# Paired expert-up products: operand layouts with high and low parts side by side, result stores moved to the sync queue, and fewer unpaired chunks

A Trainium2 kernel in raw Bass, reviewed for correctness before it was run.

## The reference

~~~python
import jax, jax.numpy as jnp
from jax import lax
import numpy as np
D_MODEL = 2048
BATCH = 1
SEQ = 512
DEPTH = 1
MEM_LEN = 256
EPS = 1e-6
HG_HEADS = 6
HG_DK = 128
HG_DV = 128
HG_WIDTH = HG_HEADS * HG_DK
HG_CHUNK = 64
DIL_GROUPS = ((128, 1), (512, 4), (2048, 16))
DIL_HEADS_PER_GROUP = 4
DIL_HEADS = DIL_HEADS_PER_GROUP * len(DIL_GROUPS)
DIL_HEAD_DIM = 64
DIL_WIDTH = DIL_HEADS * DIL_HEAD_DIM
DIL_QBLOCK = 128
ALIBI_MAX = 8.0
MEM_HEADS = 4
MEM_HEAD_DIM = 128
MEM_WIDTH = MEM_HEADS * MEM_HEAD_DIM
N_BRANCH = 3
MIX_WIDTH = HG_WIDTH + DIL_WIDTH + MEM_WIDTH
N_IN = 5 * HG_WIDTH + 3 * DIL_WIDTH + MEM_WIDTH + N_BRANCH * D_MODEL
PEER_HEADS = 8
PEER_NKEYS = 128
PEER_N_EXPERTS = PEER_NKEYS * PEER_NKEYS
PEER_HALF = 128
PEER_QDIM = 2 * PEER_HALF
PEER_TOPK = 16
PEER_TBLOCK = 64
kernel_name = "hybrid_hgrn2_dilated_mem_peer_encoder"
def rmsnorm(x, g):
    xf = x.astype(jnp.float32)
    y = xf * lax.rsqrt(jnp.mean(xf * xf, axis=-1, keepdims=True) + EPS)
    return (y * g.astype(jnp.float32)).astype(x.dtype)
def hgrn2_scan(q, k, v, logf):
    B, H, S, dk = q.shape
    dv = v.shape[-1]
    n = S // HG_CHUNK
    def chunks(t):
        return jnp.moveaxis(t.reshape(B, H, n, HG_CHUNK, t.shape[-1]), 2, 0)
    mask = jnp.tril(jnp.ones((HG_CHUNK, HG_CHUNK), dtype=bool))[:, :, None]
    def step(state, inp):
        qc, kc, vc, lf = inp
        b = jnp.cumsum(lf, axis=2)
        o_inter = jnp.einsum('bhtc,bhcv->bhtv', qc * jnp.exp(b), state)
        diff = b[:, :, :, None, :] - b[:, :, None, :, :]
        decay = jnp.exp(jnp.where(mask, diff, -jnp.inf))
        a = jnp.einsum('bhtsc,bhsc->bhts', qc[:, :, :, None, :] * decay, kc)
        o_intra = jnp.einsum('bhts,bhsv->bhtv', a, vc)
        b_last = b[:, :, -1:, :]
        new_state = jnp.exp(b_last[:, :, 0, :])[..., None] * state + jnp.einsum(
            'bhsc,bhsv->bhcv', kc * jnp.exp(b_last - b), vc)
        return new_state, o_inter + o_intra
    init = jnp.zeros((B, H, dk, dv), jnp.float32)
    _, ys = lax.scan(step, init, (chunks(q), chunks(k), chunks(v), chunks(logf)))
    return jnp.moveaxis(ys, 0, 2).reshape(B, H, S, dv)
def dilated_group_attn(q, k, v, slopes, dilation, n_side):
    B, Hg, S, hd = q.shape
    offs = jnp.arange(-n_side, n_side + 1) * dilation
    bias = -slopes[:, None] * jnp.abs(offs).astype(jnp.float32)[None, :]
    scale = hd ** -0.5
    def block(i):
        start = i * DIL_QBLOCK
        qb = lax.dynamic_slice_in_dim(q, start, DIL_QBLOCK, axis=2)
        pos = start + jnp.arange(DIL_QBLOCK)
        idx = pos[:, None] + offs[None, :]
        valid = (idx >= 0) & (idx < S)
        idxc = jnp.clip(idx, 0, S - 1)
        kb = k[:, :, idxc]
        vb = v[:, :, idxc]
        s = jnp.einsum('bhqd,bhqkd->bhqk', qb, kb).astype(jnp.float32) * scale + bias[None, :, None, :]
        s = jnp.where(valid[None, None], s, -1e30)
        lse = jax.nn.logsumexp(s, axis=-1)
        p = jnp.exp(s - lse[..., None]).astype(v.dtype)
        o = jnp.einsum('bhqk,bhqkd->bhqd', p, vb)
        return o, lse
    o, lse = lax.map(block, jnp.arange(S // DIL_QBLOCK))
    o = jnp.moveaxis(o, 0, 2).reshape(B, Hg, S, hd)
    lse = jnp.moveaxis(lse, 0, 2).reshape(B, Hg, S)
    return o, lse
def token_mixer(h, mem_n, w_in, b_gate, lb_f, lb_b, g_hg, w_mem_kv, w_up, w_out):
    B, S, D = h.shape
    f32 = jnp.float32
    sizes = [HG_WIDTH] * 5 + [DIL_WIDTH] * 3 + [MEM_WIDTH] + [D_MODEL] * N_BRANCH
    cuts = np.cumsum(sizes)[:-1].tolist()
    proj = h @ w_in
    (hq, hi, hff, hfb, hgate, dq, dk, dv, mq, gate_cols) = (
        *jnp.split(proj, cuts[:9], axis=-1)[:9], proj[..., cuts[8]:])
    def heads(t, nh, d):
        return t.reshape(B, S, nh, d).transpose(0, 2, 1, 3)
    def forget(z, lb):
        f = lb + (1.0 - lb) * jax.nn.sigmoid(z.astype(f32))
        return heads(1.0 - f, HG_HEADS, HG_DK), heads(jnp.log(f), HG_HEADS, HG_DK)
    q_hg = heads(hq.astype(f32), HG_HEADS, HG_DK)
    v_hg = heads(hi.astype(f32), HG_HEADS, HG_DV)
    k_f, logf_f = forget(hff, lb_f)
    k_b, logf_b = forget(hfb, lb_b)
    o_fwd = hgrn2_scan(q_hg, k_f, v_hg, logf_f)
    flip = lambda t: jnp.flip(t, axis=2)
    o_bwd = flip(hgrn2_scan(flip(q_hg), flip(k_b), flip(v_hg), flip(logf_b)))
    o_hg = o_fwd + o_bwd
    o_hg = o_hg * lax.rsqrt(jnp.mean(o_hg * o_hg, axis=-1, keepdims=True) + EPS) * g_hg.astype(f32)
    o_hg = o_hg.transpose(0, 2, 1, 3).reshape(B, S, HG_WIDTH)
    o_hg = (o_hg * jax.nn.silu(hgate.astype(f32))).astype(h.dtype)
    dq = heads(dq, DIL_HEADS, DIL_HEAD_DIM)
    dk = heads(dk, DIL_HEADS, DIL_HEAD_DIM)
    dv = heads(dv, DIL_HEADS, DIL_HEAD_DIM)
    slopes = jnp.exp2(-ALIBI_MAX * jnp.arange(1, DIL_HEADS + 1, dtype=f32) / DIL_HEADS)
    outs, lses = [], []
    for gi, (window, dil) in enumerate(DIL_GROUPS):
        sl = slice(gi * DIL_HEADS_PER_GROUP, (gi + 1) * DIL_HEADS_PER_GROUP)
        n_side = (window // 2) // dil
        o_g, lse_g = dilated_group_attn(dq[:, sl], dk[:, sl], dv[:, sl], slopes[sl], dil, n_side)
        outs.append(o_g)
        lses.append(lse_g)
    alpha = jax.nn.softmax(jnp.stack(lses, axis=0), axis=0)
    o_dil = jnp.concatenate(
        [alpha[gi][..., None].astype(h.dtype) * outs[gi] for gi in range(len(DIL_GROUPS))], axis=1)
    o_dil = o_dil.transpose(0, 2, 1, 3).reshape(B, S, DIL_WIDTH)
    q_m = heads(mq, MEM_HEADS, MEM_HEAD_DIM)
    kv = mem_n @ w_mem_kv
    M = kv.shape[1]
    k_m = kv[..., :MEM_WIDTH].reshape(B, M, MEM_HEADS, MEM_HEAD_DIM).transpose(0, 2, 1, 3)
    v_m = kv[..., MEM_WIDTH:].reshape(B, M, MEM_HEADS, MEM_HEAD_DIM).transpose(0, 2, 1, 3)
    s_m = jnp.einsum('bhqd,bhkd->bhqk', q_m, k_m).astype(f32) * (MEM_HEAD_DIM ** -0.5)
    p_m = jax.nn.softmax(s_m, axis=-1).astype(v_m.dtype)
    o_mem = jnp.einsum('bhqk,bhkd->bhqd', p_m, v_m).transpose(0, 2, 1, 3).reshape(B, S, MEM_WIDTH)
    gates = jax.nn.sigmoid((gate_cols + b_gate).astype(f32)).reshape(B, S, N_BRANCH, D).astype(h.dtype)
    w_up_hg, w_up_dil, w_up_mem = jnp.split(w_up, [HG_WIDTH, HG_WIDTH + DIL_WIDTH], axis=0)
    merged = (gates[:, :, 0] * (o_hg @ w_up_hg)
              + gates[:, :, 1] * (o_dil @ w_up_dil)
              + gates[:, :, 2] * (o_mem @ w_up_mem))
    return merged @ w_out
def peer_ffn(h, w_q, sub_keys, expert_u, expert_v):
    B, S, D = h.shape
    T = B * S
    xt = h.reshape(T, D)
    q = (xt @ w_q).reshape(T, PEER_HEADS, 2, PEER_HALF)
    s = jnp.einsum('thpc,pnc->thpn', q, sub_keys).astype(jnp.float32)
    top_s, top_i = lax.top_k(s, PEER_TOPK)
    cand_s = top_s[:, :, 0, :, None] + top_s[:, :, 1, None, :]
    cand_i = top_i[:, :, 0, :, None] * PEER_NKEYS + top_i[:, :, 1, None, :]
    kk = PEER_TOPK * PEER_TOPK
    best_s, best_pos = lax.top_k(cand_s.reshape(T, PEER_HEADS, kk), PEER_TOPK)
    expert_idx = jnp.take_along_axis(cand_i.reshape(T, PEER_HEADS, kk), best_pos, axis=-1)
    gate = jax.nn.softmax(best_s, axis=-1).astype(h.dtype)
    nb = T // PEER_TBLOCK
    n_sel = PEER_HEADS * PEER_TOPK
    xb = xt.reshape(nb, PEER_TBLOCK, D)
    ib = expert_idx.reshape(nb, PEER_TBLOCK, n_sel)
    gb = gate.reshape(nb, PEER_TBLOCK, n_sel)
    def block(args):
        xs, idx, g = args
        u_sel = expert_u[idx]
        a = jnp.einsum('tkd,td->tk', u_sel, xs)
        hid = jax.nn.gelu(a, approximate=False) * g
        return jnp.einsum('tk,tkd->td', hid, expert_v[idx])
    out = lax.map(block, (xb, ib, gb))
    return out.reshape(B, S, D)
def setup_inputs(seed: int = 0) -> dict:
    key = jax.random.key(seed)
    ks = jax.random.split(key, 20)
    f32 = jnp.float32
    def nrm(k, shape, scale):
        return jax.random.normal(k, shape, f32) * scale
    D = D_MODEL
    return {
        "x": nrm(ks[0], (BATCH, SEQ, D), 1.0),
        "mem": nrm(ks[1], (BATCH, MEM_LEN, D), 1.0),
        "g_mix": 1.0 + nrm(ks[2], (DEPTH, D), 0.02),
        "w_in": nrm(ks[3], (DEPTH, D, N_IN), D ** -0.5),
        "b_gate": nrm(ks[4], (DEPTH, N_BRANCH * D), 0.02),
        "lb_fwd_logits": nrm(ks[5], (DEPTH + 1, HG_WIDTH), 0.1),
        "lb_bwd_logits": nrm(ks[6], (DEPTH + 1, HG_WIDTH), 0.1),
        "g_hgrn": 1.0 + nrm(ks[7], (DEPTH, HG_DV), 0.02),
        "w_mem_kv": nrm(ks[8], (DEPTH, D, 2 * MEM_WIDTH), D ** -0.5),
        "g_mem": 1.0 + nrm(ks[9], (DEPTH, D), 0.02),
        "w_up": nrm(ks[10], (DEPTH, MIX_WIDTH, D), MIX_WIDTH ** -0.5),
        "w_out": nrm(ks[11], (DEPTH, D, D), D ** -0.5),
        "g_ffn": 1.0 + nrm(ks[12], (DEPTH, D), 0.02),
        "w_peer_q": nrm(ks[13], (DEPTH, D, PEER_HEADS * PEER_QDIM), D ** -0.5),
        "peer_sub_keys": nrm(ks[14], (DEPTH, 2, PEER_NKEYS, PEER_HALF), PEER_HALF ** -0.5),
        "peer_u": nrm(ks[15], (DEPTH, PEER_N_EXPERTS, D), D ** -0.5),
        "peer_v": nrm(ks[16], (DEPTH, PEER_N_EXPERTS, D), 0.5),
        "g_final": 1.0 + nrm(ks[17], (D,), 0.02),
    }
def reference(x, mem, g_mix, w_in, b_gate, lb_fwd_logits, lb_bwd_logits, g_hgrn, w_mem_kv, g_mem,
              w_up, w_out, g_ffn, w_peer_q, peer_sub_keys, peer_u, peer_v, g_final):
    lb_f_all = jnp.cumsum(jax.nn.softmax(lb_fwd_logits.astype(jnp.float32), axis=0), axis=0)
    lb_b_all = jnp.cumsum(jax.nn.softmax(lb_bwd_logits.astype(jnp.float32), axis=0), axis=0)
    for l in range(DEPTH):
        h = rmsnorm(x, g_mix[l])
        mem_n = rmsnorm(mem, g_mem[l])
        x = x + token_mixer(h, mem_n, w_in[l], b_gate[l], lb_f_all[l], lb_b_all[l], g_hgrn[l],
                            w_mem_kv[l], w_up[l], w_out[l])
        x = x + peer_ffn(rmsnorm(x, g_ffn[l]), w_peer_q[l], peer_sub_keys[l], peer_u[l], peer_v[l])
    return rmsnorm(x, g_final)
_drawn_inputs = setup_inputs
def setup_inputs(seed=0):
    import zlib
    import numpy as np
    out = dict(_drawn_inputs(seed))
    spreads = {}
    factors = {'b_gate': 5.08, 'g_hgrn': 14.327, 'g_mem': 7.655, 'g_final': 7.988, 'g_ffn': 3.147}
    for name, (base, spread) in spreads.items():
        noise = np.random.default_rng([zlib.crc32(name.encode()), seed]).standard_normal(out[name].shape)
        drawn = base * np.exp(spread * noise) if base else spread * noise
        out[name] = __import__('jax').numpy.asarray(drawn.astype(out[name].dtype))
    for name, factor in factors.items():
        out[name] = (out[name] * factor).astype(out[name].dtype)
    return out
~~~

## The kernel before

This version passed the check below.

Parts that the change does not touch are left out, as marked.

~~~python
from contextlib import ExitStack
import concourse.bass as bass
from concourse import mybir
ALU = mybir.AluOpType
ACT = mybir.ActivationFunctionType
F32 = mybir.dt.float32
F32R = mybir.dt.float32r
U32 = mybir.dt.uint32
I32 = mybir.dt.int32
AX_X = mybir.AxisListType.X
P = 128
D = 2048
KT = D // P
T = 512
TT = T // P
MEM = 256
MT = MEM // P
EPS = 1e-6
HG = 6
DIL_G = 3
DIL_S = 2
MH = 4
PH = 8
TOPK = 16
NK = 128
LEVELS = [64, 32, 16, 8, 4, 2, 1]
HT = 8
HW = HT * P
DMW = T + 3 * P
NEG = -3.0e38
N_KV = 2 * MH
N_MQ = MH
N_DIL = 3 * DIL_G
N_MEM_GATES = 4
N_DIL_GATES = 4
N_D = N_DIL + N_DIL_GATES
N_HGC = 5
N_HG_GATES = 6
N_H = N_HGC + N_HG_GATES
N_GATE = 3 * KT
C_MQ = N_KV
C_MG = C_MQ + N_MQ
C_D = C_MG + N_MEM_GATES
C_H = C_D + DIL_S * N_D
C_UP = C_H + HG * N_H
C_OUT = C_UP + KT
C_PQ = C_OUT + KT
C_U = C_PQ + 2 * PH
C_V = C_U + NK
HALVES = 2 * (C_V + NK)
U_1, U_2 = 14, 8
TD = T - P
EXTRA = 32
TV = TD - EXTRA
E_GROUPS = P // EXTRA
E_SLOTS = P // E_GROUPS
E_BLOCK = E_SLOTS // 2
TURNS = EXTRA * KT // P
TURN_K = KT // TURNS
DVE_LOWS = 3
TG = TD // P
NE = NK * NK
HID_BLOCK = 16
ROW_BUFS = 3
ROW_LAG = 4
N_INDEX = 16
PAIRS_FROM = U_1 + U_2 + 2
PAIRS = (NK - PAIRS_FROM) // 2
SEVEN = ["11", "s1", "s2", "12", "s3", "s4", "22"]
PAIR_BANKS = [(2, 0, 1, 3), (6, 4, 5, 7)]
TH = T // 2
assert PAIRS % 4 == 0 and 2 * PAIRS_FROM % 4 == 0
assert N_MEM_GATES + DIL_S * N_DIL_GATES + HG * N_HG_GATES == N_GATE
DILATIONS = (1, 4, 16)
REACH = 64
C_ID, C_ONE, C_DM = 0, P, 2 * P
C_SCAN = C_DM + 3 * DMW
C_IOTA = C_SCAN + TT * (P + 1)
C_IO16 = C_IOTA + P
C_SL = C_IO16 + TOPK
NCONST = C_SL + 12
P_MIX, P_MEM, P_FFN, P_FIN = 0, KT, 2 * KT, 3 * KT
P_BG = 4 * KT
P_LBF = P_BG + N_GATE
P_LBB = P_LBF + 2 * HG
P_HG = P_LBB + 2 * HG
NPRM = P_HG + 1
class Steps:
# ... lines 89 to 93 left out
    def done(self, instruction, name):
        assert self.names[self.next % self.n] == name, (self.names[self.next % self.n], name)
        self.next += 1
        instruction.then_inc(self.sem, 1)
    def at(self, name, it=0):
        return it * self.n + (self.base + self.where[name])
    def wait(self, eng, name, it=0):
        eng.wait_ge(self.sem, self.at(name, it))
    def wait_iterations(self, eng, it):
        eng.wait_ge(self.sem, it * self.n + self.base)
# ... lines 104 to 127 left out
PREPARED_AT = [0, 2, 3, 5, 6, 8, 9, 11]
PREPARED_FIRST = [1, 3, 4, 6, 7, 9, 10, 12]
FIRST_PRODUCT_BANK = [0, 1, 2, 3, 1, 2, 3, 1]
FIRST_DVE_LOWS = [5, 7, 9, 11]
VALUE_BANK = [0, 1, 2] * 5 + [1]
# ... lines 133 to 152 left out
GATHERS = gathers_at()
def rows_added_at(q):
    return [e for what, e in GATHERS.get(q - ROW_LAG, []) if what == "row"]
T_READY = [8, 10, 12]
SCATTERS = [(tt, TOPK * h + k) for h in range(PH) for tt in range(TG) for k in range(TOPK)]
def key_tiles(g, tt):
    return (0, TT) if g == 0 else (tt, tt + 1)
TRIPLES = [(tt, a) for tt in range(TT) for a in range(2)]
# ... lines 161 to 194 left out
def topk_names():
    dve = ["cp"]
    for w, s in ((0, "ma"), (1, "ia"), (None, "mr"), (2, "mb"), (3, "ib")):
        dve += [f"wait{w}"] * (w is not None) + [f"{s}{x}{p}" for x in range(TT) for p in range(2)]
    dve += ["if", "cand"]
    for w, s in ((4, "Ma"), (5, "Ia"), (None, "Mr"), (6, "Mb"), (7, "Ib")):
        dve += [f"wait{w}"] * (w is not None) + [f"{s}{x}" for x in range(TT)]
    return dve + ["sub", "hi", "lo", "hif", "lof", "eq0", "pr0", "out0", "eq1", "pr1", "out1"]
def encoder_block_kernel(nc, x_t, mem_t, const, level_mask, params, sub_keys_t,
                         w_kv, w_in, w_up, w_out, w_pq, w_u, w_v, out_t):
    ctx = ExitStack()
    with ctx:
        def sb(name, shape, dt=F32):
            return ctx.enter_context(nc.sbuf_tensor(name, shape, dt))
        def sem(name):
            return ctx.enter_context(nc.semaphore(name))
        def dram(name, shape):
            return nc.dram_tensor(name, shape, F32, kind="Internal").ap()
# ... lines 213 to 233 left out
        WA = 15400
# ... lines 235 to 242 left out
        psum = ctx.enter_context(nc.psum_tensor("banks", [P, 8, T], F32))
# ... lines 244 to 325 left out
        UP = ["bg", "m1", "m2", "m3", "a1", "a2"]
# ... lines 327 to 344 left out
        def norm_bank(r):
            return bank[7 - r % 2]
        def carve(at, *shape):
            n = 1
            for k in shape:
# ... lines 350 to 357 left out
        class Area:
            def __init__(self, at=0):
                self.at = at
            def __call__(self, *shape):
# ... lines 362 to 437 left out
        phi = tab[:, 384:448].bitcast(U32).rearrange("p (a b) -> p a b", a=TT)
        plo = tab[:, 448:512].bitcast(U32).rearrange("p (a b) -> p a b", a=TT)
        phif = tab[:, 512:576].rearrange("p (a b) -> p a b", a=TT)
        plof = tab[:, 576:640].rearrange("p (a b) -> p a b", a=TT)
        bsum = tab[:, 768:800]
        brcp = tab[:, 800:832]
        skt = tab[:, 1024:1024 + 2 * NK].rearrange("p (a b) -> p a b", a=2)
        eg = qpt
        y = carve(0, KT, T)
        a = Area(2 * T)
        operand_t, summed_t = {}, {}
        for n in ("t2", "t1", "t4"):
            operand_t[n] = nc.alloc_sbuf_tensor_at(f"{n}_split", [P, 2, HT, TH], F32R, offset=arena_at + 4 * a.at)
            summed_t[n] = [a(HT, TH) for _ in range(2)]
        c22_parts = carve(a.at + TG * T, 2, TH)
        sums = {n: v.rearrange("p a b -> p (a b)").rearrange("p (k e) -> p k e", e=P) for n, v in
                (("s2", early_a[:]), ("s1", early_b[:, 0:2]), ("s3", early_b[:, 4:6]))}
        sums["s4"] = sums["s2"]
        t3_parts = [tab[:, 0:4 * TH].rearrange("p (k t) -> p k t", k=4),
                    early_b[:, 2:4].rearrange("p a b -> p (a b)").rearrange("p (k t) -> p k t", k=4)]
        shared_parts = cst[:, C_SCAN:C_SCAN + 2 * TH].rearrange("p (z t) -> p z t", z=2)
        quads = eg.rearrange("p a b -> p (a b)").rearrange("p (h c t) -> p c h t", h=2, c=2)
        a = Area(2 * T)
        yv = a(KT, T)
        rows = a(ROW_BUFS, D)
        gsb = early_b[:].rearrange("p a b -> p (a b)").rearrange("p (r j t) -> p r j t", r=2, j=4)
# ... lines 464 to 508 left out
        def _(sp):
            def stream(w, first):
                skip = 4 if first == 0 else 0
                for s in range(skip):
                    sp.dma_start(raw[s][:], w[s]).then_inc(w_loaded[s], 16)
                with sp.Fori(skip // 4, w.shape[0] // 4) as i:
                    for s in range(4):
                        sp.wait_ge(w_lo_made, 4 * i + (first + s - 3))
# ... lines 517 to 521 left out
                    s = n % 4
                    sp.wait_ge(w_lo_made, first + n - 3)
                    sp.dma_start(raw[s][:], w[n]).then_inc(w_loaded[s], 16)
                    if w is w_in and n in range(24, 40):
                        sp.wait_ge(zeros_made, 1)
                        sp.dma_start(gates_dram[HT * (n - 24):HT * (n - 23)].rearrange("j p t -> p j t"), zeros)\
                            .then_inc(gates_zeroed, 16)
                    if n < len(pieces):
                        q = pieces[n]
                        if q >= 4:
                            sp.wait_ge(v_moved[q % 4], 16 * (q // 4))
                        sp.dma_start(row_pieces[q // KT, q % KT], w_v[q]).then_inc(v_moved[q % 4], 16)
            def load_pair(i):
                def load(name, half):
                    sp.dma_start(raw[raw_of[name]][:], w_u[4 * i + (2 * PAIRS_FROM + half)])\
                        .then_inc(w_loaded[raw_of[name]], 16)
                if isinstance(i, int) and i == 0:
                    for s, name in enumerate(("11", "12", "21", "22")):
                        sp.wait_ge(w_lo_made, 2 * (C_U + PAIRS_FROM) + s - 3)
                        load(name, s)
                else:
                    sp.wait_ge(pair_sum, 4 * i + 3)
                    load("11", 0)
                    load("21", 2)
                    sp.wait_ge(pair_sum, 4 * i + 4)
                    load("12", 1)
                    sp.wait_ge(pair_lo, 7 * i + 7)
                    load("22", 3)
            def stream_values(w, first):
                def load(s):
                    sp.dma_start(raw[s][:], w[s]).then_inc(w_loaded[s], 16)
                def gates(r):
                    sp.dma_start(gsb[:, r, :, 0:TV], gates_dram[4 * r:4 * r + 4][:, :, 0:TV].rearrange("j p t -> p j t"))\
                        .then_inc(gates_read[r], 16)
                def residual(part):
                    two = slice(2 * part, 2 * part + 2)
                    sp.dma_start(yv[:, two], res_dram[two].rearrange("k p t -> p k t")).then_inc(residual_in[part], 16)
                sp.wait_ge(pair_sum, 4 * PAIRS + 3)
                load(0)
                load(2)
                for t in range(TG):
                    sp.wait_ge(gates_added[t], 16 * P)
                sp.wait_ge(pair_lo, 7 * PAIRS + 2)
                gates(0)
                sp.wait_ge(pair_sum, 4 * PAIRS + 4)
                load(1)
                sp.wait_ge(pair_lo, 7 * PAIRS + 5)
                gates(1)
                sp.wait_ge(pair_lo, 7 * PAIRS + 7)
                load(3)
                sp.wait_ge(pair_done, 7 * PAIRS - 4)
                def low_made(s, x):
                    by_dve, by_pool = lows_before(s, x)
                    if isinstance(s, int) and s == 0 and x in FIRST_DVE_LOWS or not isinstance(s, int) and x < DVE_LOWS:
                        sp.wait_ge(value_low, by_dve + 1)
                    else:
                        sp.wait_ge(w_lo_made, by_pool + (first + 1))
                for n in range(4, KT):
                    low_made(0, n - 4)
                    sp.dma_start(raw[n % 4][:], w[n]).then_inc(w_loaded[n % 4], 16)
                    for part in {4: (0,), 5: (1,), 6: (2, 3), 7: (4,), 8: (5,), 9: (6,), 10: (7,)}.get(n, ()):
                        residual(part)
                with sp.Fori(1, w.shape[0] // KT) as s:
                    for x in range(KT):
                        if x < 4:
# ... lines 587 to 590 left out
            m = p = 0
            for w in (w_kv, w_in, w_up, w_out, w_pq):
                if any(w is x for x in (w_in, w_up, w_out)):
                    count = min(w.shape[0], 2 * NK - p)
                    stream_and_move(w, m, range(p, p + count))
                    p += count
                else:
                    stream(w, m)
                m += w.shape[0]
            assert m == 2 * C_U and p == 2 * NK
            stream(w_u[0:2 * PAIRS_FROM], m)
            load_pair(0)
            with sp.Fori(1, PAIRS) as i:
                load_pair(i)
            stream_values(w_v, 2 * C_V)
        @block.gpsimd
        def _(pool):
            def low_halves(first, end):
                with pool.Fori(first // 4, end // 4) as i:
                    for s in range(4):
                        pool.wait_ge(w_hi_made, 4 * i + (s + 1))
                        nc.gpsimd.tensor_tensor(wlo[s][:], raw[s][:], whi[s][:], ALU.subtract).then_inc(w_lo_made, 1)
            def odd_tiles(r, src, his, lows):
                for k in range(1, KT, 2):
                    norm[r][0].wait(pool, f"hi{k}")
                    odd_low[r].done(nc.gpsimd.tensor_tensor(lows[:, k], src[:, k], his[:, k], ALU.subtract), f"lo{k}")
            low_halves(0, 4)
            odd_tiles(0, src_mem, mhi, mlo)
            assert 2 * C_PQ % 4 == 0
            low_halves(4, 2 * C_PQ + 4)
            odd_tiles(2, y, xhi, xlo)
            low_halves(2 * C_PQ + 4, 2 * (C_U + PAIRS_FROM))
            gate_values = gates_dram.rearrange("j i (t o) -> (j i t) o", o=1)
            def add_gate(tt, e):
# ... lines 625 to 643 left out
            def gather_extra_act(j):
                if j == 0:
                    pool.wait_ge(extra_in, 16)
                    for b in range(2):
                        pool.wait_ge(gelu_out[b], 16 * (NK // 2) + 16)
                nc.gpsimd.indirect_dma_start(extra_act[:, j:j + 1], None, act_values,
                                             bass.IndirectOffsetOnAxis(extra_act_index[:, j:j + 1], 0))\
# ... lines 651 to 676 left out
        def _(act):
            A = nc.scalar
            def round_half(q, s, first=False):
                act.wait_ge(w_loaded[s], 16 * q + 16)
                if not first:
                    act.wait_ge(half_done, 4 * q + (s - 3))
                A.activation(whi[s][:], raw[s][:], ACT.Copy).then_inc(w_hi_made, 1)
            def ahead(n, i, per, part):
                m = 2 * n + 4 + part
# ... lines 686 to 736 left out
            for c in range(N_KV):
# ... lines 738 to 740 left out
                chunk_ready(c, 0, 2)
                A.activation(kvm[:, c], acc[c % 2][:, 0:MEM], ACT.Copy).then_inc(acc_free, 1)
                ahead(c, 0, 2, 1)
                if c < 3:
# ... lines 745 to 752 left out
            with act.Fori(0, N_MQ // 2) as i:
                for u in range(2):
                    ahead(C_MQ + u, i, 2, 0)
                    chunk_ready(C_MQ + u, i, 2)
                    A.activation(qm[:, 2 * i + u], acc[u][:], ACT.Copy).then_inc(acc_free, 1)
                    ahead(C_MQ + u, i, 2, 1)
            def gate_chunk_out(n, i, per, b, waited):
                act.wait_ge(gate_out[b], waited + 16)
                A.activation(gst[:, b], acc[n % 2][:], ACT.Copy).then_inc(acc_free, 1)
            def gate_store(n, i, per, b, tile):
                act.wait_ge(acc_free, i * per + (n + 3))
# ... lines 764 to 831 left out
            act.dma_start(early_b[:], mix_dram[2:HT].rearrange("k p t -> p k t")).then_inc(mix_in[0], 16)
            def hg_head(p, v, last=False):
                i = 2 * p + v
                per = 2 * N_H
                first = C_H + N_H * v
                for c in range(N_HGC - 1):
# ... lines 838 to 841 left out
                    if c == 0:
                        hd.wait_iterations(act, i)
                        A.activation(hq, a_[:], ACT.Copy).then_inc(acc_free, 1)
                    elif c == 1:
                        A.activation(hv, a_[:], ACT.Copy).then_inc(acc_free, 1)
                    else:
                        A.activation(hf[:, c - 2], a_[:], ACT.Sigmoid).then_inc(acc_free, 1)
# ... lines 849 to 909 left out
            def mix_high(k):
                if k in (0, HT):
                    act.wait_ge(mix_in[k // HT], 32 if k == 0 else 16)
                if k == KT - 1:
                    hd.wait(act, "o2", HG - 1)
                A.activation(xhi[:, k], mix_tile(k), ACT.Copy).then_inc(mix_hi, 1)
            with act.Fori(0, HG // 2 - 1) as p:
                for v in range(2):
# ... lines 918 to 945 left out
            for k in range(KT):
                up.wait(act, "a2", KT - 2 if k < KT - 1 else KT - 1)
                if k == 0:
                    act.wait_ge(half_done, 2 * C_OUT)
                A.activation(xhi[:, k], merged[:, k], ACT.Copy).then_inc(merged_hi, 1)
                if k == 1:
                    ahead(C_UP + 1, E2, 2, 1)
# ... lines 953 to 978 left out
            def query_chunk(u, i):
                chunk_ready(C_PQ + u, i, 2)
                A.activation(qpt[:, u], acc[u][:], ACT.Copy).then_inc(acc2_free, 1)
                ahead(C_PQ + u, i, 2, 1)
            ahead(C_PQ, 0, 2, 0)
# ... lines 984 to 987 left out
            with act.Fori(1, PH) as i:
# ... lines 989 to 993 left out
                query_chunk(1, i)
            def expert_chunk(c, i, per, beside=None, after=None, staging=eg):
                n = C_U + c
                u = c % 2
# ... lines 998 to 1001 left out
                if after is not None:
                    after()
                act.wait_ge(gelu_out[u], i * (8 * per) + 16 * (c // 2) + 16)
                A.activation(staging[:, u], acc[n % 2][:], ACT.Gelu).then_inc(acc2_free, 1)
                ahead(n, i, per, 1)
                act.wait_ge(acc2_free, i * per + (2 * PH + c + 3))
                act.dma_start(act_dram[i * per + c], staging[:, u]).then_inc(gelu_out[u], 16)
            def expert_chunks(first, count, staging=eg):
                with act.Fori(0, count // 2) as i:
# ... lines 1011 to 1018 left out
            def operand_hi(i, u, name):
# ... lines 1020 to 1022 left out
                else:
                    act.wait_ge(pair_sum, 16 * i + (4 * (u + 1) + int(name[1])))
                if isinstance(n, int) and n <= 4:
                    act.wait_ge(half_done, 2 * (C_U + PAIRS_FROM) + n - 4)
                else:
                    act.wait_ge(pair_done, n - 4)
                A.activation(whi[operand_slot(u, name)][:], operand_source(name), ACT.Copy).then_inc(pair_hi, 1)
            def last_chunk_ahead(c, names, beside=None):
                operand_hi(0, 0, names[0])
                if beside is not None:
                    beside()
                chunk_ready(C_U + c, 0, 2)
                act.wait_ge(gelu_out[c % 2], 16 * (c // 2) + 16)
                A.activation(eg[:, c % 2], acc[c % 2][:], ACT.Gelu).then_inc(acc2_free, 1)
                operand_hi(0, 0, names[1])
                act.wait_ge(acc2_free, 2 * PH + c + 3)
                act.dma_start(act_dram[c], eg[:, c % 2]).then_inc(gelu_out[c % 2], 16)
            def quarter_sums_hi():
                for k, n in enumerate(("t1", "t2", "t4")):
                    act.wait_ge(t_step, T_READY[k])
                    A.activation(operand_t[n][:, 0], summed_t[n][1], ACT.Copy).then_inc(t_hi, 1)
            def third_sum_hi():
                act.wait_ge(half_done, 2 * (C_U + PAIRS_FROM) - 1)
                for k in range(2):
                    A.activation(xhi[:, 4 * k:4 * k + 4, TH:T], t3_parts[k], ACT.Copy).then_inc(t_hi, 1)
            quarter_sums_hi()
            last_chunk_ahead(PAIRS_FROM - 2, ("11", "s1"))
            last_chunk_ahead(PAIRS_FROM - 1, ("s2", "12"), third_sum_hi)
            def load_gates(s, r):
                act.dma_start(gsb[:, r, :, 0:TV], gates_dram[bass.ds(8 * s + 4 * r, 4)][:, :, 0:TV].rearrange("j p t -> p j t"))\
                    .then_inc(gates_read[r], 16)
            def load_gelu(s, k):
                act.dma_start(agb[:, k % 4, 0:TV], act_dram[8 * s + k, :, 0:TV]).then_inc(gelu_in[k % 4], 16)
            def hidden(s, k, half):
                act.wait_ge(hid_product, 8 * s + (k + 1))
                A.activation(xhi[:, 8 * half + k, 0:TV], product_at(s, k), ACT.Copy).then_inc(hid_hi, 1)
            def gelu_after_product(k):
                act.wait_ge(hid_product, k + 1)
# ... lines 1061 to 1063 left out
            def value_hi(s):
                act.wait_ge(w_loaded[s], 16 * (2 * C_V // 4) + 16)
                act.wait_ge(pair_done, 7 * PAIRS - 3 + s)
                A.activation(whi[s][:], raw[s][:], ACT.Copy).then_inc(w_hi_made, 1)
            def pair(i, u, last=False):
                a, b, c, d = PAIR_BANKS[u % 2]
# ... lines 1070 to 1073 left out
                def gelu(v):
                    A.activation(v, v, ACT.Gelu).then_inc(pair_gelu, 1)
                def copy(into, of):
                    A.activation(into, bank[of][:], ACT.Copy).then_inc(pair_copied, 1)
                following = (i + 1, 0) if u == 3 else (i, u + 1)
                done(1)
# ... lines 1080 to 1100 left out
                else:
                    operand_hi(*following, "s1")
                result(3)
                gelu(quads[:, 1, 1])
                if last:
                    hidden(0, 2, 0)
                    hidden(0, 3, 0)
                    value_hi(1)
                    for k in range(4, 8):
                        hidden(0, k, 0)
                        gelu_after_product(k)
                    value_hi(2)
                else:
                    operand_hi(*following, "s2")
                    operand_hi(*following, "12")
                result(6)
                gelu(eg.rearrange("p a b -> p (a b)")[:, TH:3 * TH])
                act.wait_ge(pair_gelu, 12 * i + (3 * (u + 1) + 3))
                for b in range(2):
                    act.dma_start(act_dram[8 * i + (PAIRS_FROM + 2 * u + b)].rearrange("p (h t) -> p h t", h=2), quads[:, b]).then_inc(gelu_out[b], 16)
                if last:
                    value_hi(3)
            with act.Fori(0, PAIRS // 4 - 1) as i:
                for u in range(4):
                    pair(i, u)
            for k in range(4):
                load_gelu(0, k)
            for u in range(4):
                pair(PAIRS // 4 - 1, u, u == 3)
            for b in range(2):
                act.wait_ge(gelu_out[b], 16 * (NK // 2) + 16)
            def sub_block(s, par, prepare, more):
                for x in range(KT):
# ... lines 1134 to 1143 left out
                    if isinstance(s, int) and s == 15:
                        if x == 0:
                            act.wait_ge(rows_added, E_SLOTS + P)
                            for c in range(4):
                                A.activation(saved[:, T * c:T * c + T], bank[4 + c], ACT.Copy).then_inc(sparse_saved, 1)
                        if x < KT - 4:
                            round_half((2 * C_V + KT * s + x + 4) // 4, (x + 4) % 4)
# ... lines 1151 to 1171 left out
        def _(dve):
            V = nc.vector
# ... lines 1174 to 1386 left out
            def hg_head(pair, v, last=False):
# ... lines 1388 to 1407 left out
                def level_diff(l):
                    L = LEVELS[l]
# ... lines 1410 to 1425 left out
                for l in range(7):
                    L = LEVELS[l]
# ... lines 1428 to 1488 left out
            def mix_low(k):
                dve.wait_ge(mix_hi, k + 1)
                V.tensor_tensor(xlo[:, k], mix_tile(k), xhi[:, k], ALU.subtract).then_inc(mix_lo, 1)
            with dve.Fori(0, HG // 2 - 1) as pair:
                for v in range(2):
# ... lines 1494 to 1500 left out
            def merged_low(k):
                dve.wait_ge(merged_hi, k + 1)
                V.tensor_tensor(xlo[:, k], merged[:, k], xhi[:, k], ALU.subtract).then_inc(merged_lo, 1)
            def merge_tile(u, i, last=False):
                j = 2 * i + u
                between = merged_low if last else (lambda k: None)
# ... lines 1507 to 1531 left out
            for k in range(5, KT):
                merged_low(k)
            def residual_tile(u, i, last=False):
                dve.wait_ge(xres_in[u], 16 * i + 16)
                dve.wait_ge(half_done, 4 * i + (2 * C_OUT + 2 * u + 2))
# ... lines 1537 to 1635 left out
            index_step(14, V.tensor_scalar(act_sparse, hid_sparse, float(T), small[:, 78:79], ALU.mult, ALU.add))
            index_step(15, V.tensor_copy(act_index, act_sparse))
            index_step(16, V.tensor_copy(gate_sparse, sel[:, 2, TT - 1]))
            step = [0]
            def quarter_step(ins):
                step[0] += 1
                ins.then_inc(t_step, 1)
                dve.wait_ge(t_step, step[0])
            def quarter(v, a_, b):
                return v[:, HT * a_:HT * a_ + HT, TH * b:TH * b + TH]
            (h11, h12, h21, h22), (l11, l12, l21, l22) = ([quarter(v, a_, b) for a_ in range(2) for b in range(2)]
                                                          for v in (xhi, xlo))
            other = summed_t["t4"][0]
            quarter_step(V.tensor_tensor(other, l22, l12, ALU.subtract))
            for k, part in enumerate(t3_parts):
                four = slice(4 * k, 4 * k + 4)
                quarter_step(V.tensor_tensor(part, h22[:, four], h12[:, four], ALU.subtract))
                quarter_step(V.tensor_tensor(part, part, other[:, four], ALU.add))
            t1, t2, t4 = (summed_t[n][1] for n in ("t1", "t2", "t4"))
            quarter_step(V.tensor_tensor(other, l12, l11, ALU.subtract))
            quarter_step(V.tensor_tensor(t1, h12, h11, ALU.subtract))
            quarter_step(V.tensor_tensor(t1, t1, other, ALU.add))
            assert step[0] == T_READY[0]
            quarter_step(V.tensor_tensor(t2, h22, t1, ALU.subtract))
            quarter_step(V.tensor_tensor(t2, t2, l22, ALU.add))
            assert step[0] == T_READY[1]
            quarter_step(V.tensor_tensor(t4, h21, t2, ALU.subtract))
            quarter_step(V.tensor_tensor(t4, t4, l21, ALU.add))
            assert step[0] == T_READY[2]
            for k, n in enumerate(("t1", "t2", "t4")):
                dve.wait_ge(t_hi, k + 1)
                V.tensor_tensor(operand_t[n][:, 1], summed_t[n][1], operand_t[n][:, 0], ALU.subtract).then_inc(t_lo, 1)
            def third_sum_low():
                for k in range(2):
                    dve.wait_ge(t_hi, 4 + k)
                    V.tensor_tensor(xlo[:, 4 * k:4 * k + 4, TH:T], t3_parts[k], xhi[:, 4 * k:4 * k + 4, TH:T],
                                    ALU.subtract).then_inc(t_lo, 1)
            def weights_in(i, u, *names):
                for n in names:
                    dve.wait_ge(w_loaded[raw_of[n]], 64 * i + 16 * (pair_load + u) + 16)
            def weight_sum(i, u, k):
                a11, a12, a21, a22 = (raw[s][:] for s in range(4))
                if k == 1:
                    weights_in(i, u, "21", "22")
                    ins = V.tensor_tensor(sums["s1"], a21, a22, ALU.add)
                if k == 2:
                    weights_in(i, u, "11")
                    dve.wait_ge(pair_sum, 16 * i + (4 * (u + 1) + 1))
                    ins = V.tensor_tensor(sums["s2"], sums["s1"], a11, ALU.subtract)
                if k == 3:
                    ins = V.tensor_tensor(sums["s3"], a11, a21, ALU.subtract)
                if k == 4:
                    weights_in(i, u, "12")
                    ins = V.tensor_tensor(sums["s4"], a12, sums["s2"], ALU.subtract)
                ins.then_inc(pair_sum, 1)
            def operand_lo(i, u, name):
                dve.wait_ge(pair_hi, operand_number(i, u, name))
                s = operand_slot(u, name)
                V.tensor_tensor(wlo[s][:], operand_source(name), whi[s][:], ALU.subtract).then_inc(pair_lo, 1)
            weight_sum(0, 0, 1)
            weight_sum(0, 0, 2)
# ... lines 1697 to 1701 left out
            operand_lo(0, 0, "12")
            def pair(i, u, last=False):
                a, b, c, _ = (bank[n][:].rearrange("p (z t) -> p z t", z=2) for n in PAIR_BANKS[u % 2])
                def done(j):
# ... lines 1706 to 1708 left out
                def stored(n):
                    dve.wait_ge(gelu_out[n], 64 * i + 16 * (PAIRS_FROM // 2 + u) + 16)
                def add(out, x, y_):
                    V.tensor_tensor(out, x, y_, ALU.add).then_inc(pair_out, 1)
# ... lines 1713 to 1805 left out
            def value_low_half(n):
                m = 2 * C_V + n
                dve.wait_ge(w_hi_made, m + 1)
                V.tensor_tensor(wlo[m % 4][:], raw[m % 4][:], whi[m % 4][:], ALU.subtract).then_inc(value_low, 1)
            for s in range(16):
                for x in range(KT):
# ... lines 1812 to 1841 left out
        def _(pe):
            M = nc.tensor
            def pe_loop(first, end):
                return nc.Fori(first, end, engines=bass.OrderedEngineSet([mybir.EngineType.PE]), hint_back_edge=True)
            def half(m, s, out, tiles, k0, first, last, his=xhi, los=xlo, ready=None, width=T, low=None):
                if low is None:
                    pe.wait_ge(w_lo_made, m + 1)
# ... lines 1849 to 1890 left out
            def tiles_split(r):
                return lambda k: (odd_low[r] if r in odd_low and k % 2 else norm[r][1]).wait(pe, f"lo{k}")
            pe.wait_ge(consts_in, 32)
            pe.wait_ge(norm_constants, 2)
# ... lines 1895 to 2097 left out
            for x, u, halves in ((0, 0, 1), (0, 1, 0), (1, 0, 2), (1, 1, 1)):
                merge_half(u, 0, x, halves, None if u else lambda k: pe.wait_ge(mix_lo, k + 1))
            with pe.Fori(1, KT // 2) as i:
                for u in range(2):
                    for x in range(2):
                        merge_half(u, i, x)
            up.wait(pe, "m3", KT - 2)
            first_pair(C_OUT, lambda k: pe.wait_ge(merged_lo, k + 1))
            with pe.Fori(1, KT // 2) as i:
                for u in range(2):
# ... lines 2108 to 2131 left out
            def expert_chunks(first, count):
                with pe.Fori(0, count // 2) as i:
                    for u in range(2):
                        n = C_U + first + u
                        take_acc2(n, i, 2)
                        for x in range(2):
                            chunk_half(n, i, 2, x)
            take_acc2(C_U, 0, 2)
            for x in range(2):
                chunk_half(C_U, 0, 2, x)
                if x == 0:
                    scores_of(1, PH - 1)
            take_acc2(C_U + 1, 0, 2)
            chunk(C_U + 1, 0, 2)
            expert_chunks(2, PAIRS_FROM - 2)
            for n in PAIR_BANKS[1][1:3]:
                M.matmul(bank[n][:], xhi[:, KT - 1, 0:P], xhi[:, KT - 1], start=True, stop=True)
            def product_of(i, u, name, into, k0, b0, split=x_split, fresh=False):
                pe.wait_ge(pair_lo, operand_number(i, u + 1, name))
                s = operand_slot(u, name)
                cols = slice(b0, b0 + TH)
                first_half = bank[into][:, 0:TH]
                both = bank[into][:].rearrange("p (z t) -> p z t", z=2)
                for k in range(HT):
                    M.matmul(both, whi[s][:, k], split[:, :, k0 + k, cols], start=fresh and k == 0, stop=False,
                             skip_group_check=True)
                    ins = M.matmul(first_half, wlo[s][:, k], split[:, 0, k0 + k, cols], start=False, stop=k == HT - 1,
                                   skip_group_check=True)
                ins.then_inc(pair_done, 1)
            def pair(i, u):
                a, b, c, d = PAIR_BANKS[u % 2]
                def copied(j):
                    pe.wait_ge(pair_copied, 12 * i + (3 * u + j))
                pe.wait_ge(pair_out, 24 * i + (6 * u + 6))
                product_of(i, u, "11", a, 0, 0, fresh=True)
                pe.wait_ge(t_lo, 1)
                product_of(i, u, "s1", d, 0, 0, operand_t["t1"], fresh=True)
                pe.wait_ge(t_lo, 2)
                copied(1)
                product_of(i, u, "s2", b, 0, 0, operand_t["t2"])
                product_of(i, u, "12", a, HT, 0)
                pe.wait_ge(t_lo, 5)
                copied(3)
                product_of(i, u, "s3", b, 0, TH)
                product_of(i, u, "s4", c, HT, TH)
                pe.wait_ge(pair_out, 24 * i + (6 * (u + 2) + 2))
                product_of(i, u, "22", b, 0, 0, operand_t["t4"])
            with pe_loop(0, PAIRS // 4 - 1) as i:
                for u in range(4):
                    pair(i, u)
            for u in range(4):
                pair(PAIRS // 4 - 1, u)
            pe.sem_inc(half_done, 4 * PAIRS)
            pe.wait_ge(acc2_free, 2 * PH + PAIRS_FROM + 2)
            def low_of(s, x):
                by_dve, by_pool = lows_before(s, x)
                if (x in FIRST_DVE_LOWS) if isinstance(s, int) and s == 0 else (x < DVE_LOWS):
                    return value_low, by_dve + 1
                return w_lo_made, by_pool + (2 * C_V + 1)
            def sub_block_products(s, par):
                first = isinstance(s, int) and s == 0
                for x in range(KT):
                    used = [v for v in range(x - KT, x) if VALUE_BANK[v % KT] == VALUE_BANK[x]][-1]
                    if not first or used >= 0:
                        pe.wait_ge(y_added, KT * s + (used + 1))
                    if not first and x == 0:
                        pe.wait_ge(hid_lo, 8 * s + 8)
                    if isinstance(s, int) and s == 15 and x == 2:
# ... lines 2200 to 2211 left out
                    half(m, (2 * C_V + x) % 4, value_bank(x)[:, 0:TV], list(range(8)), 8 * par, True, True, width=TV, low=low_of(s, x),
                         ready=(lambda k: pe.wait_ge(hid_lo, k + 1)) if first and x == 0 else None)\
                        .then_inc(half_done, 1)
            sub_block_products(0, 0)
# ... lines 2216 to 2245 left out
def kernel(**inputs):
# ... lines 2247 to 2250 left out
    a = {k: np.asarray(v) for k, v in inputs.items()}
    def cols(v):
        return v.reshape(-1, P).T
    def rows(v):
# ... lines 2255 to 2289 left out
    args = [nc.dram_tensor(n, x.shape, _mybir.dt.from_np(x.dtype), kind="ExternalInput").ap()
            for n, x in arrays.items()]
    out = nc.dram_tensor("out_t", [KT, P, T], _mybir.dt.float32, kind="ExternalOutput").ap()
# ... lines 2293 to 2297 left out
~~~

## The change

The expert-up phase multiplies pairs of weight chunks by a seven-product scheme whose moving operands are split into a high and a low part. The change lays the two parts side by side for the three summed operands, for the first quarter of x and for the third sum, so that most of the matmuls that take both parts stream 512 contiguous values. It also moves the store of each finished pair from the scalar queue to the sync queue, two pairs behind the weight loads. With pairs cheaper, only 16 chunks instead of 24 are computed the plain way, which leaves 56 pairs.

~~~diff
--- before.py
+++ after.py
@@ -47,9 +47,9 @@
 C_PQ = C_OUT + KT
 C_U = C_PQ + 2 * PH
 C_V = C_U + NK
 HALVES = 2 * (C_V + NK)
-U_1, U_2 = 14, 8
+U_1, U_2 = 10, 4
 TD = T - P
 EXTRA = 32
 TV = TD - EXTRA
 E_GROUPS = P // EXTRA
@@ -446,10 +446,11 @@
         y = carve(0, KT, T)
         a = Area(2 * T)
         operand_t, summed_t = {}, {}
         for n in ("t2", "t1", "t4"):
-            operand_t[n] = nc.alloc_sbuf_tensor_at(f"{n}_split", [P, 2, HT, TH], F32R, offset=arena_at + 4 * a.at)
-            summed_t[n] = [a(HT, TH) for _ in range(2)]
+            operand_t[n] = nc.alloc_sbuf_tensor_at(f"{n}_split", [P, HT, 2, TH], F32R, offset=arena_at + 4 * a.at)
+            both_parts = a(HT, 2, TH)
+            spare_t, summed_t[n] = both_parts[:, :, 0], both_parts[:, :, 1]
         c22_parts = carve(a.at + TG * T, 2, TH)
         sums = {n: v.rearrange("p a b -> p (a b)").rearrange("p (k e) -> p k e", e=P) for n, v in
                 (("s2", early_a[:]), ("s1", early_b[:, 0:2]), ("s3", early_b[:, 4:6]))}
         sums["s4"] = sums["s2"]
@@ -530,8 +531,13 @@
                         q = pieces[n]
                         if q >= 4:
                             sp.wait_ge(v_moved[q % 4], 16 * (q // 4))
                         sp.dma_start(row_pieces[q // KT, q % KT], w_v[q]).then_inc(v_moved[q % 4], 16)
+            def store_pair(i):
+                sp.wait_ge(pair_gelu, 3 * i + 6)
+                for b in range(2):
+                    sp.dma_start(act_dram[2 * i + (PAIRS_FROM + b)].rearrange("p (h t) -> p h t", h=2), quads[:, b])\
+                        .then_inc(gelu_out[b], 16)
             def load_pair(i):
                 def load(name, half):
                     sp.dma_start(raw[raw_of[name]][:], w_u[4 * i + (2 * PAIRS_FROM + half)])\
                         .then_inc(w_loaded[raw_of[name]], 16)
@@ -544,8 +550,10 @@
                     load("11", 0)
                     load("21", 2)
                     sp.wait_ge(pair_sum, 4 * i + 4)
                     load("12", 1)
+                    if not isinstance(i, int):
+                        store_pair(i - 2)
                     sp.wait_ge(pair_lo, 7 * i + 7)
                     load("22", 3)
             def stream_values(w, first):
                 def load(s):
@@ -564,12 +572,14 @@
                 sp.wait_ge(pair_lo, 7 * PAIRS + 2)
                 gates(0)
                 sp.wait_ge(pair_sum, 4 * PAIRS + 4)
                 load(1)
+                store_pair(PAIRS - 2)
                 sp.wait_ge(pair_lo, 7 * PAIRS + 5)
                 gates(1)
                 sp.wait_ge(pair_lo, 7 * PAIRS + 7)
                 load(3)
+                store_pair(PAIRS - 1)
                 sp.wait_ge(pair_done, 7 * PAIRS - 4)
                 def low_made(s, x):
                     by_dve, by_pool = lows_before(s, x)
                     if isinstance(s, int) and s == 0 and x in FIRST_DVE_LOWS or not isinstance(s, int) and x < DVE_LOWS:
@@ -599,9 +609,10 @@
                 m += w.shape[0]
             assert m == 2 * C_U and p == 2 * NK
             stream(w_u[0:2 * PAIRS_FROM], m)
             load_pair(0)
-            with sp.Fori(1, PAIRS) as i:
+            load_pair(1)
+            with sp.Fori(2, PAIRS) as i:
                 load_pair(i)
             stream_values(w_v, 2 * C_V)
         @block.gpsimd
         def _(pool):
@@ -1039,13 +1050,14 @@
                 act.dma_start(act_dram[c], eg[:, c % 2]).then_inc(gelu_out[c % 2], 16)
             def quarter_sums_hi():
                 for k, n in enumerate(("t1", "t2", "t4")):
                     act.wait_ge(t_step, T_READY[k])
-                    A.activation(operand_t[n][:, 0], summed_t[n][1], ACT.Copy).then_inc(t_hi, 1)
+                    A.activation(operand_t[n][:, :, 0], summed_t[n], ACT.Copy).then_inc(t_hi, 1)
             def third_sum_hi():
                 act.wait_ge(half_done, 2 * (C_U + PAIRS_FROM) - 1)
+                A.activation(xhi[:, 0:HT, TH:T], xlo[:, 0:HT, 0:TH], ACT.Copy).then_inc(t_hi, 1)
                 for k in range(2):
-                    A.activation(xhi[:, 4 * k:4 * k + 4, TH:T], t3_parts[k], ACT.Copy).then_inc(t_hi, 1)
+                    A.activation(xlo[:, 4 * k:4 * k + 4, 0:TH], t3_parts[k], ACT.Copy).then_inc(t_hi, 1)
             quarter_sums_hi()
             last_chunk_ahead(PAIRS_FROM - 2, ("11", "s1"))
             last_chunk_ahead(PAIRS_FROM - 1, ("s2", "12"), third_sum_hi)
             def load_gates(s, r):
@@ -1114,11 +1126,8 @@
                     operand_hi(*following, "s2")
                     operand_hi(*following, "12")
                 result(6)
                 gelu(eg.rearrange("p a b -> p (a b)")[:, TH:3 * TH])
-                act.wait_ge(pair_gelu, 12 * i + (3 * (u + 1) + 3))
-                for b in range(2):
-                    act.dma_start(act_dram[8 * i + (PAIRS_FROM + 2 * u + b)].rearrange("p (h t) -> p h t", h=2), quads[:, b]).then_inc(gelu_out[b], 16)
                 if last:
                     value_hi(3)
             with act.Fori(0, PAIRS // 4 - 1) as i:
                 for u in range(4):
@@ -1644,15 +1653,15 @@
             def quarter(v, a_, b):
                 return v[:, HT * a_:HT * a_ + HT, TH * b:TH * b + TH]
             (h11, h12, h21, h22), (l11, l12, l21, l22) = ([quarter(v, a_, b) for a_ in range(2) for b in range(2)]
                                                           for v in (xhi, xlo))
-            other = summed_t["t4"][0]
+            other = spare_t
             quarter_step(V.tensor_tensor(other, l22, l12, ALU.subtract))
             for k, part in enumerate(t3_parts):
                 four = slice(4 * k, 4 * k + 4)
                 quarter_step(V.tensor_tensor(part, h22[:, four], h12[:, four], ALU.subtract))
                 quarter_step(V.tensor_tensor(part, part, other[:, four], ALU.add))
-            t1, t2, t4 = (summed_t[n][1] for n in ("t1", "t2", "t4"))
+            t1, t2, t4 = (summed_t[n] for n in ("t1", "t2", "t4"))
             quarter_step(V.tensor_tensor(other, l12, l11, ALU.subtract))
             quarter_step(V.tensor_tensor(t1, h12, h11, ALU.subtract))
             quarter_step(V.tensor_tensor(t1, t1, other, ALU.add))
             assert step[0] == T_READY[0]
@@ -1663,13 +1672,13 @@
             quarter_step(V.tensor_tensor(t4, t4, l21, ALU.add))
             assert step[0] == T_READY[2]
             for k, n in enumerate(("t1", "t2", "t4")):
                 dve.wait_ge(t_hi, k + 1)
-                V.tensor_tensor(operand_t[n][:, 1], summed_t[n][1], operand_t[n][:, 0], ALU.subtract).then_inc(t_lo, 1)
+                V.tensor_tensor(operand_t[n][:, :, 1], summed_t[n], operand_t[n][:, :, 0], ALU.subtract).then_inc(t_lo, 1)
             def third_sum_low():
                 for k in range(2):
-                    dve.wait_ge(t_hi, 4 + k)
-                    V.tensor_tensor(xlo[:, 4 * k:4 * k + 4, TH:T], t3_parts[k], xhi[:, 4 * k:4 * k + 4, TH:T],
+                    dve.wait_ge(t_hi, 5 + k)
+                    V.tensor_tensor(xlo[:, 4 * k:4 * k + 4, TH:T], t3_parts[k], xlo[:, 4 * k:4 * k + 4, 0:TH],
                                     ALU.subtract).then_inc(t_lo, 1)
             def weights_in(i, u, *names):
                 for n in names:
                     dve.wait_ge(w_loaded[raw_of[n]], 64 * i + 16 * (pair_load + u) + 16)
@@ -2145,38 +2154,43 @@
             chunk(C_U + 1, 0, 2)
             expert_chunks(2, PAIRS_FROM - 2)
             for n in PAIR_BANKS[1][1:3]:
                 M.matmul(bank[n][:], xhi[:, KT - 1, 0:P], xhi[:, KT - 1], start=True, stop=True)
-            def product_of(i, u, name, into, k0, b0, split=x_split, fresh=False):
+            def product_of(i, u, name, into, moving, fresh=False):
                 pe.wait_ge(pair_lo, operand_number(i, u + 1, name))
                 s = operand_slot(u, name)
-                cols = slice(b0, b0 + TH)
                 first_half = bank[into][:, 0:TH]
                 both = bank[into][:].rearrange("p (z t) -> p z t", z=2)
                 for k in range(HT):
-                    M.matmul(both, whi[s][:, k], split[:, :, k0 + k, cols], start=fresh and k == 0, stop=False,
-                             skip_group_check=True)
-                    ins = M.matmul(first_half, wlo[s][:, k], split[:, 0, k0 + k, cols], start=False, stop=k == HT - 1,
+                    M.matmul(both, whi[s][:, k], moving(k), start=fresh and k == 0, stop=False, skip_group_check=True)
+                    ins = M.matmul(first_half, wlo[s][:, k], moving(k)[:, 0], start=False, stop=k == HT - 1,
                                    skip_group_check=True)
                 ins.then_inc(pair_done, 1)
+            def sum_of(n):
+                return lambda k: operand_t[n][:, k]
+            def beside(v):
+                return lambda k: v[:, k].rearrange("p (z t) -> p z t", z=2)
+            def apart(cols):
+                return lambda k: x_split[:, :, HT + k, cols]
             def pair(i, u):
                 a, b, c, d = PAIR_BANKS[u % 2]
                 def copied(j):
                     pe.wait_ge(pair_copied, 12 * i + (3 * u + j))
                 pe.wait_ge(pair_out, 24 * i + (6 * u + 6))
-                product_of(i, u, "11", a, 0, 0, fresh=True)
+                pe.wait_ge(t_hi, 4)
+                product_of(i, u, "11", a, beside(xhi), fresh=True)
                 pe.wait_ge(t_lo, 1)
-                product_of(i, u, "s1", d, 0, 0, operand_t["t1"], fresh=True)
+                product_of(i, u, "s1", d, sum_of("t1"), fresh=True)
                 pe.wait_ge(t_lo, 2)
                 copied(1)
-                product_of(i, u, "s2", b, 0, 0, operand_t["t2"])
-                product_of(i, u, "12", a, HT, 0)
+                product_of(i, u, "s2", b, sum_of("t2"))
+                product_of(i, u, "12", a, apart(slice(0, TH)))
                 pe.wait_ge(t_lo, 5)
                 copied(3)
-                product_of(i, u, "s3", b, 0, TH)
-                product_of(i, u, "s4", c, HT, TH)
+                product_of(i, u, "s3", b, beside(xlo))
+                product_of(i, u, "s4", c, apart(slice(TH, T)))
                 pe.wait_ge(pair_out, 24 * i + (6 * (u + 2) + 2))
-                product_of(i, u, "22", b, 0, 0, operand_t["t4"])
+                product_of(i, u, "22", b, sum_of("t4"))
             with pe_loop(0, PAIRS // 4 - 1) as i:
                 for u in range(4):
                     pair(i, u)
             for u in range(4):
~~~

## The check

The check is the build for the chip, then a run in the instruction-level simulator with its race detector on. The run must end, and the outputs must be finite and agree with the reference within bounds. The ways it can end:

A. it passes
B. a data race: two accesses to the same memory (SBUF, PSUM or DRAM) that nothing orders, a PSUM bank conflict among them
C. a semaphore race: a wait that different increments can meet, or an increment or clear that is not ordered with a wait and can change what the wait sees
D. deadlock or hang: instructions wait on each other for ever, whether the build finds the cycle, the simulator stops, or the run times out
E. NaN or inf turns up in an output or on the way
F. wrong values: finite, but they differ from the reference by more than the check allows
G. a read of memory that was never written or still holds another tile's data, or an access out of bounds
H. the build refuses the kernel: no space, an operand or instruction that the hardware rules do not allow, or a check of the builder such as low-precision accumulation
I. the chip stops the program with an error

## The review, before the run

**Counts after `U_1, U_2 = 10, 4`.** PAIRS_FROM is 16 and PAIRS is 56. Both asserts hold (56 % 4 and 32 % 4 are 0). U_1 and U_2 stay even, as loops over `count // 2` need. `gelu_out[b]` gets 16·8 from the chunks and 16·56 from the pairs. Its first wait (c = 0) is for 16, so it starts at 16 and ends at 1040 = `16 * (NK // 2) + 16`.

**Store coverage.** The loop `sp.Fori(2, PAIRS)` stores pairs 0 to 53, and `stream_values` stores 54 and 55. The threshold `3 * i + 6` and the row `2 * i + (PAIRS_FROM + b)` equal the old ones with 4i+u written as one index.

**Reuse of `quads`.** For pair g, `stored(n)` waits for `16 * (PAIRS_FROM // 2 + g) + 16`, so pair g-1 has left the buffer. At most one store per `gelu_out[b]` is in flight. Two issuing queues on one semaphore have a precedent in `gates_read`.

**Deadlock over the later store (least trust).** The store of g-1 is issued in `load_pair(g + 1)`, after sum 4 of pair g. DVE must therefore make sum 4 of pair g before it blocks in `stored` of pair g, and that body is not shown.
- s4 feeds the sixth product, and its slot frees after the second. The first result, C11, exists only after the fourth.
- The prologue ends with `operand_lo(0, 0, "12")`, and `load("12")` waits on sum 4 alone. Sum 4 therefore belongs right after that, ahead of C11.
- The wait on `pair_gelu` for i-2 precedes, in ACT order, the "22" high half of pair i-1 on which `load("22")` already waited. It adds no cycle.
- At the tail, `load(1)` precedes `store_pair(PAIRS - 2)`, so `value_hi(1)` is not held up. `load(3)` precedes `store_pair(PAIRS - 1)`. Loads 4 and up are needed only after the last gelu.
- The `gates_added` wait already gated the last pair through `load(1)`.

**Summed operands.** The view `a(HT, 2, TH)` covers the same 4096 words as before, so `c22_parts` and the `yv`/`rows` reuse do not move. `spare_t` is the high half of t4, last in the tuple. Its last read is step 8, and ACT writes there only after step 12. The low part overwrites its own input address for address. `carve` must accept three dimensions; its body is not shown.

**x quarters.** After `half_done >= 2 * (C_U + PAIRS_FROM) - 1`, PE has finished with tiles 0–7 for the plain chunks. DVE's reads of l11, h12 and l12 finished before t_step 12, which ACT has already waited for.
- ACT copies l11 into h12's place, then writes T3 high over l11. DVE then writes T3 low over l12.
- `xhi[:, k]` becomes [h11 | l11] and `xlo[:, k]` becomes [T3 high | T3 low]. "12" and "s4" still read the untouched rows HT and up.
- `t_hi` counts three sums, then the copy (4), then two parts (5 and 6). DVE waits for `5 + k`, PE waits for 4 before "11", and `t_lo` 5 before "s3" covers the rest.
- Reading l11 and then overwriting it on ACT is a same-engine write after read with no wait between. The in-order queue covers it; a strict detector is the remaining risk. The Trainium skill (VectorE: DVE Perf Modes) warns about same-engine read after write, which this is not.

**Last pair.** `hidden` writes `xhi[:, k, 0:352]`. Its old guard had to outlast "s3", because 352 > 256. "11" finishes earlier, and the low writes to xlo still need only "s3".

**Shapes and numerics.** Every moving operand is [P, 2, TH], matching `both`. `moving(k)[:, 0]` is the high part in all three forms. All these tensors stay F32R, and copying the already rounded l11 is exact. Products and bank order are unchanged, as are the accumulate flags.

**Expressions.** `i - 2` on a loop value follows `n - 4`, and scaling an affine value follows `it * self.n`.

Chances: A 0.80, B 0.07, C 0.02, D 0.05, E 0.005, F 0.02, G 0.01, H 0.02, I 0.005.

Forecast: A.

## The result

The version failed with a data race.

~~~text
RaceCondition: Single-core race (core 0)
WRITE(x_split) without proper synchronization with prior op READ(x_split) which is Activation instruction #1085, but this WRITE is only synchronized with Activation instructions through #1081.
Prior Instruction I-6792 : ACT Activation wait:S[half_done]>=343 out=[dt.float32r@x_split_set+256:[[16384, 128], [512, 8], [1, 256]]] in=[dt.float32r@x_split_set+8192:[[16384, 128], [512, 8], [1, 256]], 0, 1, 0] func=ActivationFunctionType.Copy  update:S[quarter_sum_hi]++1
Current Instruction I-6793 : ACT Activation out=[dt.float32r@x_split_set+8192:[[16384, 128], [512, 4], [1, 256]]] in=[dt.float32@constants_set+256:[[3616, 128], [1, 1024]], 0, 1, 0] func=ActivationFunctionType.Copy  update:S[quarter_sum_hi]++1
Prior Instruction Traceback:
  File 
~~~

## The repair

A later version passed the same check. Against the failing version:

~~~diff
--- before.py
+++ after.py
@@ -1049,18 +1049,19 @@
                 act.wait_ge(acc2_free, 2 * PH + c + 3)
                 act.dma_start(act_dram[c], eg[:, c % 2]).then_inc(gelu_out[c % 2], 16)
             def quarter_sums_hi():
                 for k, n in enumerate(("t1", "t2", "t4")):
                     act.wait_ge(t_step, T_READY[k])
                     A.activation(operand_t[n][:, :, 0], summed_t[n], ACT.Copy).then_inc(t_hi, 1)
             def third_sum_hi():
                 act.wait_ge(half_done, 2 * (C_U + PAIRS_FROM) - 1)
                 A.activation(xhi[:, 0:HT, TH:T], xlo[:, 0:HT, 0:TH], ACT.Copy).then_inc(t_hi, 1)
+                act.wait_ge(t_hi, 4)
                 for k in range(2):
                     A.activation(xlo[:, 4 * k:4 * k + 4, 0:TH], t3_parts[k], ACT.Copy).then_inc(t_hi, 1)
             quarter_sums_hi()
             last_chunk_ahead(PAIRS_FROM - 2, ("11", "s1"))
             last_chunk_ahead(PAIRS_FROM - 1, ("s2", "12"), third_sum_hi)
             def load_gates(s, r):
                 act.dma_start(gsb[:, r, :, 0:TV], gates_dram[bass.ds(8 * s + 4 * r, 4)][:, :, 0:TV].rearrange("j p t -> p j t"))\
                     .then_inc(gates_read[r], 16)
             def load_gelu(s, k):
~~~

## Why

**The fault.** It is in `third_sum_hi`, on the scalar engine:

`A.activation(xhi[:, 0:HT, TH:T], xlo[:, 0:HT, 0:TH], ACT.Copy).then_inc(t_hi, 1)`

`A.activation(xlo[:, 4 * k:4 * k + 4, 0:TH], t3_parts[k], ACT.Copy).then_inc(t_hi, 1)`

The first instruction reads the low parts of the first quarter, tiles 0 to 7, columns 0 to 255. The second, for k = 0, writes tiles 0 to 3 of the same columns. No wait stands between them. This is a write after read on one engine, and the detector did not take queue order as the order.

**Matching the message to the code.**
- A row of `x_split` is 16384 words, so the low half starts at 8192.
- The prior instruction reads `x_split_set+8192` over 8 tiles of 256 and writes `x_split_set+256`. That is the copy of the low quarter into the place of the upper-right high quarter.
- Its wait, `S[half_done]>=343`, is `2 * (C_U + PAIRS_FROM) - 1`: the constants give C_U = 156, and PAIRS_FROM is 16.
- The current instruction writes `x_split_set+8192` over 4 tiles from 1024 contiguous words of `constants_set+256`. That is `t3_parts[0]`, which is `tab[:, 0:4*TH]`. The tool prints no wait for it.

The detector says that this write is ordered with scalar-engine work "only synchronized with Activation instructions through #1081". The read is #1085, so it lies past that point. The `half_done` wait before the copy speaks of earlier work and cannot cover the copy itself.

**Why the earlier version was clean here.** There, `third_sum_hi` wrote only `xhi` from `t3_parts` and read nothing that it later overwrote. Reading one part of `x_split` and then overwriting it on the same engine came with the new layout.

**The repair.** One line is added after the copy:

`act.wait_ge(t_hi, 4)`

`quarter_sums_hi` gives three increments of `t_hi` and the copy gives the fourth. The two later increments in `third_sum_hi` come after the wait. The value 4 can therefore be reached only when the copy has completed. The one wait covers both trips of `for k in range(2)`; k = 1 overwrites tiles 4 to 7, which the copy also read.

The line adds a real completion edge, so it orders the two accesses and does not hide them. Nothing else differs in the version that passed. The move of the stores to the sync queue, the `[P, HT, 2, TH]` operands, the new `U_1, U_2` and the `5 + k` waits on DVE thus have nothing to do with this failure.

**Not settled.** The printed text does not show which wait gave the scalar engine its knowledge up to #1081. It also does not show whether the failing version would have produced right values, since the check stopped at the race.

## On a chip

Harm looks unlikely, and the objection is mostly the checker's; this was not run on a chip. The Trainium skill (ScalarE: Activation LUTs) gives 0.833 ns per element and about 93 ns of overlap between consecutive ACTIVATEs. The copy streams 2048 elements per partition, so if it reads in access-pattern order, each element that the next instruction overwrites was read some 750 ns or more before that instruction could write there; no measurement of a same-engine write after read is shown.

## The review in hindsight

The review found the exact place and chose the wrong letter. It wrote: "Reading l11 and then overwriting it on ACT is a same-engine write after read with no wait between. The in-order queue covers it; a strict detector is the remaining risk." It gave B 0.07, forecast A, and named the store's deadlock as the place of least trust.

The step that went wrong is "The in-order queue covers it". It took queue order as enough for this pair and gave a detector that does not accept it only a small chance. It then cited a skill warning about read after write in order to set the hazard apart, although a warning about one kind of hazard does not clear another.

The kernel itself pointed the other way. `quarter_step` makes DVE wait on its own semaphore after every step: `dve.wait_ge(t_step, step[0])`. Step 5 reads `other` and step 6 overwrites it, which is the same kind of reuse, and there it has a wait. The new lines in `third_sum_hi` have the same shape without one. With the race detector named as part of the check, an unclosed access pair in changed code should have been the forecast.

The rest holds: the deadlock, count and layout arguments agree with a repaired version that passed with those lines unchanged.

## What to carry to other kernels

When a layout change makes an engine read a region and then overwrite it with its own next instruction, look for a wait on the first instruction's completion; this race detector did not accept queue order on one engine for a write after read. An increment that the first instruction already makes may serve: count what the semaphore holds by then, check that no other increment can bring it to that value, and wait for it. A kernel that puts self-waits on similar reuse elsewhere gives a pattern to hold the new code against.
